# A change to a kernel

A Trainium2 kernel in raw Bass. Each change is traced through the code before it is run; then its result is given, and at the end why.

## The inputs

From the reference program:

~~~python
D_MODEL = 1024
BATCH = 1
SEQ = 512
DEPTH = 2
DEC_BATCH = 1
DEC_SEQ = 64
PAST_LEN = 128
CHUNK = 64
LEFT_CHUNKS = 8
BAND_PAST = LEFT_CHUNKS * CHUNK
BAND = BAND_PAST + CHUNK
N_HEADS = 16
HEAD_DIM = D_MODEL // N_HEADS
REL_CLIP = 128
N_REL = 2 * REL_CLIP + 1
CONV_WIDTH = 31
CONV_STATE = CONV_WIDTH - 1
N_GROUPS = 4
EXPERTS_PER_GROUP = 8
N_EXPERTS = N_GROUPS * EXPERTS_PER_GROUP
TOP_K_IN_GROUP = 2
D_EXPERT = D_MODEL // 4
N_MIXERS = 2
N_ATTN_LAYERS = (DEPTH + 1) // 2
N_CONV_LAYERS = DEPTH // 2
RMS_EPS = 1e-6
LN_EPS = 1e-5
KV_KEEP = min(BAND_PAST, PAST_LEN)
kernel_name = 'streaming_chunkattn_conformerconv_hmoe'
_drawn_inputs = setup_inputs
def setup_inputs(seed: int = 0) -> dict:
    key = jax.random.key(seed)
    ks = jax.random.split(key, 26)
    f32 = jnp.float32
    D = D_MODEL
    A, C, L = N_ATTN_LAYERS, N_CONV_LAYERS, DEPTH
    def nrm(k, shape, scale):
        return jax.random.normal(k, shape, f32) * scale
    return {
        'x_prompt': nrm(ks[0], (BATCH, SEQ, D), 1.0),
        'x_sample': nrm(ks[1], (DEC_BATCH, DEC_SEQ, D), 1.0),
        'cache_attn_k': nrm(ks[2], (A, DEC_BATCH, KV_KEEP, N_HEADS, HEAD_DIM), 1.0),
        'cache_attn_v': nrm(ks[3], (A, DEC_BATCH, KV_KEEP, N_HEADS, HEAD_DIM), 1.0),
        'cache_conv': nrm(ks[4], (C, DEC_BATCH, CONV_STATE, D), 0.5),
        'norm_mix': 1.0 + nrm(ks[5], (L, D), 0.05),
        'norm_ffn': 1.0 + nrm(ks[6], (L, D), 0.05),
        'norm_final': 1.0 + nrm(ks[7], (D,), 0.05),
        'w_qkv': nrm(ks[8], (A, D, 3 * D), D ** -0.5),
        'w_o': nrm(ks[9], (A, D, D), D ** -0.5),
        'rel_table': nrm(ks[10], (A, N_HEADS, N_REL), 0.5),
        'w_pw1': nrm(ks[11], (C, D, 2 * D), D ** -0.5),
        'b_pw1': nrm(ks[12], (C, 2 * D), 0.02),
        'w_dw': nrm(ks[13], (C, CONV_WIDTH, D), CONV_WIDTH ** -0.5),
        'b_dw': nrm(ks[14], (C, D), 0.02),
        'ln_g': 1.0 + nrm(ks[15], (C, D), 0.05),
        'ln_b': nrm(ks[16], (C, D), 0.02),
        'w_pw2': nrm(ks[17], (C, D, D), D ** -0.5),
        'b_pw2': nrm(ks[18], (C, D), 0.02),
        'w_group': nrm(ks[19], (L, D, N_GROUPS), D ** -0.5),
        'b_group': nrm(ks[20], (L, N_GROUPS), 0.01),
        'w_router': nrm(ks[21], (L, D, N_EXPERTS), D ** -0.5),
        'b_router': nrm(ks[22], (L, N_EXPERTS), 0.01),
        'w_gate': nrm(ks[23], (L, N_EXPERTS, D, D_EXPERT), D ** -0.5),
        'w_up': nrm(ks[24], (L, N_EXPERTS, D, D_EXPERT), D ** -0.5),
        'w_down': nrm(ks[25], (L, N_EXPERTS, D_EXPERT, D), D_EXPERT ** -0.5),
    }
def setup_inputs(seed=0):
    import zlib
    import numpy as np
    out = dict(_drawn_inputs(seed))
    spreads = {}
    factors = {'ln_b': 2.939}
    for name, (base, spread) in spreads.items():
        noise = np.random.default_rng([zlib.crc32(name.encode()), seed]).standard_normal(out[name].shape)
        drawn = base * np.exp(spread * noise) if base else spread * noise
        out[name] = __import__('jax').numpy.asarray(drawn.astype(out[name].dtype))
    for name, factor in factors.items():
        out[name] = (out[name] * factor).astype(out[name].dtype)
    return out
~~~

## The kernel

This version passes the check below. Parts that the changes do not touch are left out, as marked.

~~~python
from contextlib import ExitStack
import concourse.bass as bass
from concourse import mybir
F32 = mybir.dt.float32
I32 = mybir.dt.int32
ALU = mybir.AluOpType
ACT = mybir.ActivationFunctionType
AX = mybir.AxisListType
P = 128
ROWS64 = 64
BIG = 3.0e38
class Steps:
    def __init__(self, engine, sem):
        self.engine, self.sem, self.base, self.count = engine, sem, 0, 0
    def done(self, instruction):
        instruction.then_inc(self.sem, 1)
        self.count += 1
        self.engine.wait_ge(self.sem, self.base + self.count)
# ... lines 19 to 28 left out
def encoder(nc, x_prompt, x_sample, cache_attn_k, cache_attn_v, cache_conv,
# ... lines 30 to 33 left out
    SEQ, D = x_prompt.shape[1:]
    DEC = x_sample.shape[1]
    TOKENS = SEQ + DEC
    TILES = SEQ // P + 1
    rows = [P] * (TILES - 1) + [DEC]
    C = D // P
    KEEP, HEADS, HD = cache_attn_k.shape[2:]
# ... lines 41 to 43 left out
    TAPS = w_dw.shape[1]
    STATE = TAPS - 1
# ... lines 46 to 51 left out
    HALF = D // 2
    CAP = P // 2
    EPAIRS = EXPERTS // 2
    MAXQ = (TOKENS - 1) // CAP
    OVER = 2 * ((2 * TOKENS // CAP + 1) // 2)
    OPAIRS = OVER // 2
    RC = GROUPS + EXPERTS
    assert HD == CHUNK == DEC and HEADS * HD == D and KEEP == P and C == 8 and FC == 2
    SCALE = float(HD) ** -0.5
    KCOLS = SEQ + KEEP + DEC
    WIN = 2 * P
    EXT = P - 1 + WIN
    SPAN = STATE + SEQ + STATE + DEC
    OUTS = SPAN - STATE
    COPIES = P // HEADS
    STEPS = TILES
    with ExitStack() as ctx:
# ... lines 69 to 72 left out
        psum = ctx.enter_context(nc.psum_tensor("bank", [P, 8, 512], F32))
        bank = [psum[:, i, :] for i in range(8)]
        bias_rows = nc.dram_tensor("bias_rows", [P, HEADS, EXT], F32).ap()
        SLOTS = (EXPERTS + OVER) * CAP
        x_rows = nc.dram_tensor("x_rows", [TOKENS, D], F32).ap()
# ... lines 78 to 84 left out
        work = sb("work", [P, 5952])
# ... lines 86 to 102 left out
        before = sb("before", [P, TILES, EXPERTS])
# ... lines 104 to 148 left out
        xt = xt_flat[:, 0:C * TOKENS].rearrange("p (c t) -> p c t", c=C)
        xf = xt_flat[:].rearrange("p (j d) -> p j d", j=TILES)
        xf_pc = xt_flat[:].rearrange("p (j q c) -> p j c q", j=TILES, c=C)
        xw = work[:, 0:C * TOKENS].rearrange("p (c t) -> p c t", c=C)
        junk = work[:, C * TOKENS:C * TOKENS + D]
# ... lines 154 to 158 left out
        def cut(flat, sizes):
            out, at = [], 0
            for n in sizes:
                out.append(flat[:, at:at + n])
                at += n
            assert at <= flat.shape[1], (at, flat.shape)
            return out
        W3 = 3 * C * P
        part = cut(ring[:, 0, :], [W3, W3] + [TOKENS + DEC, KCOLS, (TILES + 1) * P] * 2 + [2 * SEQ])
# ... lines 168 to 173 left out
        bias = part[1].rearrange("p (h m) -> p h m", h=HEADS)
# ... lines 175 to 177 left out
        part = cut(work[:], [PROBS * 2 * SEQ, 2 * 2 * P, 2 * P, EXT + 1])
# ... lines 179 to 182 left out
        ot = xn_flat[:, 0:C * TOKENS].rearrange("p (c t) -> p c t", c=C)
# ... lines 184 to 190 left out
        raw, conv_cache = part[0], part[1][0:STATE, :]
# ... lines 192 to 194 left out
        part = cut(work[:], [2 * C * P, 2 * C * P, SPAN, SPAN, TOKENS])
        wp = [part[1 - s].rearrange("p (w c n) -> p w c n", w=2, c=C) for s in range(2)]
        u = part[2:4]
        sig = part[4]
        dw_flat = xn_flat[:, 0:C * TOKENS]
        dw = dw_flat.rearrange("p (c t) -> p c t", c=C)
        w2 = ring[:, 1, 0:C * D].rearrange("p (c n) -> p c n", c=C)
        NV = TAPS + 5
        rest = ring[:, 1, C * D:]
        SIDE = 11
        LAST_SIDE, LAST_PE = 7, 11
        LAST_DVE = LAST_SIDE + LAST_PE
        part = cut(rest, [C * NV, C * STATE, NV, NV, C * 2 * STATE] + [OUTS] * 4)
# ... lines 208 to 210 left out
        cvec = part[2:4]
# ... lines 212 to 214 left out
        GT = TOKENS // 2
        acc_at = C * NV + C * STATE + 2 * NV + C * 2 * STATE
# ... lines 217 to 220 left out
        tails = [a[:, C * TOKENS:C * TOKENS + 4 * P] for a in (xn_flat, xt_flat)] + [diag_flat[:]]
        diag = [tails[k // 4][:, k % 4 * P:(k % 4 + 1) * P] for k in range(LAST_PE)]
        sq = xt_flat[:, 0:C * TOKENS].rearrange("p (c t) -> p c t", c=C)
# ... lines 224 to 228 left out
        dve_steps = sem("dve_steps"); act_steps = sem("act_steps"); pool_steps = sem("pool_steps")
# ... lines 230 to 257 left out
        glu_mm = sem("glu_mm"); sig_done = sem("sig_done"); glu_done = sem("glu_done");
        u_filled = sem("u_filled"); last_done = sem("last_done"); conv_done = sem("conv_done"); prod_done = sem("prod_done"); side_done = sem("side_done")
# ... lines 260 to 265 left out
        def norm_act(act, steps, n, j):
# ... lines 267 to 270 left out
            nc.scalar.activation(ss[0:r, 1, j:j + 1], ss[0:r, 0, j:j + 1], ACT.Sqrt, bias=eps[0:r, :],
                                 scale=1.0 / D).then_inc(rooted, 1)
        def norm_dve(dve, steps, n, j):
# ... lines 274 to 280 left out
            nc.vector.scalar_tensor_tensor(out, x[0:r, j, :], ss[0:r, 2, j:j + 1], gain[0:r, 0, :], ALU.mult,
                                           ALU.mult).then_inc(normed, 1)
        TURN_BANKS = ((0, 1), (2, 7))
        def turn_pe(pe, n, j):
            r, at = rows[j], TILES * n + j
            pe.wait_ge(normed, at + 1)
            if at >= 2:
                pe.wait_ge(turn_ev_a, at - 1)
                pe.wait_ge(turn_ev_d, at - 1)
            src = xf_pc if n % 2 else xn_pc
            for c in range(C):
                b = bank[TURN_BANKS[at % 2][c // 4]]
# ... lines 293 to 295 left out
        def turn_copy(eng, copy, n, j, half, done):
            r, at = rows[j], TILES * n + j
# ... lines 298 to 300 left out
            eng.wait_ge(turned, at + 1)
            src = bank[TURN_BANKS[at % 2][half]][:].rearrange("p (c t) -> p c t", c=4)
# ... lines 303 to 352 left out
        def project_pe(pe, l, act_t, w, ready):
            LAST = TILES - 1
            def half(j, h, between):
                at = 2 * TILES * l + 2 * j + h
                if 2 * j + h >= 2:
                    pe.wait_ge(proj_ev, at - 1)
# ... lines 359 to 370 left out
            def both_halves():
                pe.wait_ge(proj_ev, 2 * TILES * l + 2 * LAST - 1)
                for c in range(C):
# ... lines 374 to 379 left out
                    for h in range(2):
                        mm = nc.tensor.matmul(bank[3][h * DEC:(h + 1) * DEC, :], act_t[:, c, SEQ:TOKENS],
# ... lines 382 to 402 left out
        def project_dve(dve, steps, l, bias_row):
            LAST = TILES - 1
            def add(j, h):
                dve.wait_ge(proj_mm, 2 * TILES * l + 2 * j + h + 1)
                r, cols = rows[j], slice(h * HALF, (h + 1) * HALF)
                src = bank[3][h * DEC:(h + 1) * DEC, :] if j == LAST else bank[h if l == j == 0 else 3 + h][0:r, :]
# ... lines 409 to 444 left out
        def step(t):
            i = t - 1
            if i < 0:
                return None, DEC, KEEP + DEC, SEQ, SEQ
# ... lines 449 to 451 left out
        HT = TOKENS // 2
        def attn_pe(pe):
            def project(n, s, k, piece):
# ... lines 455 to 486 left out
                if piece == "v4":
                    pe.wait_ge(k_ev, 2 * n + 2)
                    for c in range(C // 2):
                        for e in range(2):
                            mm = nc.tensor.matmul(bank[1][e * DEC:(e + 1) * DEC, 0:P], xt_tile(2 * c + e, TILES - 1),
# ... lines 492 to 522 left out
            def values(n, s, k, t):
# ... lines 524 to 526 left out
                if t == 0:
# ... lines 528 to 530 left out
                    for j, m in ((TILES, KEEP), (TILES - 1, DEC)):
                        for h in range(2):
                            hd = slice(h * HD, (h + 1) * HD)
                            at = 0 if j == TILES else DEC
                            mm = nc.tensor.matmul(bank[2][hd, 0:DEC], vv[s][0:m, j, hd], pt[0:m, h, at:at + DEC],
# ... lines 536 to 547 left out
            def key_rows(n, s):
                pe.wait_ge(os_ev, n + 1)
                nc.tensor.transpose(bank[2][:, 0:P], kt[s][:, SEQ - KEEP:SEQ], ident[:, :])
                nc.tensor.transpose(bank[2][0:DEC, P:2 * P], kt[s][:, SEQ:TOKENS], ident[:, :]).then_inc(krow_mm, 1)
# ... lines 552 to 562 left out
            def pair(n, s, k, more):
                s2, k2 = (s + 1) % 2, k + (s + 1) // 2
                def fill(*pieces):
                    if more:
# ... lines 567 to 594 left out
            def first_value(j):
# ... lines 596 to 601 left out
                if last:
                    for c in range(C // 2):
                        for e in range(2):
                            mm = nc.tensor.matmul(bank[4][e * DEC:(e + 1) * DEC, 0:P], xt_tile(2 * c + e, j),
# ... lines 606 to 629 left out
        def attn_act(act, steps):
# ... lines 631 to 633 left out
            def small_copy(n, s):
                act.wait_ge(small_mm, n + 1)
                nc.scalar.copy(kt[s][:, TOKENS:KCOLS], bank[2][:, P:2 * P]).then_inc(small_ev, 1)
            def key_row_copy(n, s, k):
# ... lines 638 to 640 left out
                nc.scalar.copy(k_rows[0:DEC, s, 1, :], bank[2][0:DEC, P:2 * P]).then_inc(krow_ev, 1)
            def exps(n, t):
# ... lines 643 to 645 left out
                for h in range(2):
                    ins = nc.scalar.activation(prob[0:q, b, h, 0:nk], prob[0:q, b, h, 0:nk], ACT.Exp,
                                               bias=soft[0:q, b, 0, h:h + 1], accum_out=soft[0:q, b, 1, h:h + 1])
                ins.then_inc(exped, 1)
            def pt_copy(n, t):
                i, q, nk, q0, k0 = step(t)
                act.wait_ge(pt_mm, n * STEPS + t + PT_LEAD + 1)
                if i is None:
                    nc.scalar.copy(pt[:, :, 0:DEC], psum[:, 5:7, 0:DEC])
                    nc.scalar.copy(pt[0:DEC, :, DEC:2 * DEC], psum[0:DEC, 5:7, DEC:2 * DEC]).then_inc(pt_ev, 1)
                else:
                    nc.scalar.copy(pt[:, :, 0:nk], psum[:, 5:7, 0:nk]).then_inc(pt_ev, 1)
            def pair(n, s, k, more):
                s2 = (s + 1) % 2
                exps(n, 0)
                if more:
                    query_copy(n + 1, s2, 0)
                exps(n, 1)
                if more:
                    query_copy(n + 1, s2, 1)
                for t in range(STEPS):
# ... lines 667 to 671 left out
                    if t == 3 and more:
# ... lines 673 to 688 left out
        def attn_dve(dve, steps):
# ... lines 690 to 697 left out
            def value4_copy(n, s, k, b=1):
                dve.wait_ge(v4_mm, 2 * (n + 1))
                dve.wait_ge(kv_out[s], 64 * k + 16)
                rows4 = vv[s][0:DEC, TILES - 1, :]
                steps.done(V.tensor_copy(rows4, bank[b][DEC:2 * DEC, 0:P]))
                V.tensor_tensor(rows4, rows4, bank[b][0:DEC, 0:P], ALU.add).then_inc(v4_ev, 1)
            def add_bias(n, t):
# ... lines 705 to 710 left out
                here = lambda at, size: bias_pairs[0:q, dyn(n, 1), :, at:at + size].rearrange("p a h m -> p (a h) m")
                if i is None:
                    V.tensor_tensor(prob[0:q, b, :, KEEP:nk], psum[0:q, 3:5, 0:DEC], here(KEEP, DEC), ALU.add)
                    V.tensor_tensor(prob[0:q, b, :, 0:KEEP], psum[0:q, 3:5, DEC:nk], here(0, KEEP),
                                    ALU.add).then_inc(score_free, 1)
                else:
                    near = min(nk, WIN)
                    far = nk - near
                    if far:
                        V.tensor_tensor(prob[0:q, b, :, 0:far], psum[0:q, 3:5, 0:far],
                                        here(0, 1).to_broadcast([q, 2, far]), ALU.add)
                    V.tensor_tensor(prob[0:q, b, :, far:nk], psum[0:q, 3:5, far:nk], here(WIN - near, near),
# ... lines 723 to 725 left out
            def normalise(n, t):
# ... lines 727 to 730 left out
                for h in range(2):
                    ins = V.tensor_scalar(prob[0:q, b, h, 0:nk], prob[0:q, b, h, 0:nk], soft[0:q, b, 2, h:h + 1], None,
                                          ALU.mult)
                ins.then_inc(probs, 1)
            def sample_copy(n):
                dve.wait_ge(os_mm, n + 1)
                V.tensor_copy(xn_flat[:, dyn(n * TOKENS + SEQ, DEC)], bank[2][:, 0:DEC]).then_inc(os_ev, 1)
            def prompt_copy(n):
                dve.wait_ge(op_mm, n + 1)
                V.tensor_copy(xn_flat[:, dyn(n * TOKENS, SEQ)], bank[7][:]).then_inc(op_ev, 1)
            def pair(n, s, k, more):
# ... lines 742 to 744 left out
                for t in range(STEPS):
# ... lines 746 to 750 left out
                    if more and t in (1, 2):
                        key_copy(n + 1, s2, t - 1)
                if more:
# ... lines 754 to 776 left out
        def attn_sync(sp):
# ... lines 778 to 793 left out
            sp.dma_start(bias, bass.AP(bias_rows.tensor, P - 1, [[HEADS * EXT - 1, P], [EXT, HEADS], [1, WIN]])).then_inc(bias_in, 16)
# ... lines 795 to 805 left out
        def attn_pool(pool):
            def store(n, s):
# ... lines 808 to 812 left out
                for src, dst in ((k_rows[0:DEC, s, 1, :], ks_out[0, 0]), (vv[s][0:DEC, TILES - 1, :], vs_out[0, 0])):
                    pool.dma_start(heads2d(dst)[KEEP - DEC:KEEP, cols(n)], src).then_inc(kv_out[s], 16)
            pool.wait_ge(bias_in, 32)
            pool.memset(bias[0:CHUNK, :, WIN - CHUNK:WIN], -BIG).then_inc(bias_masked, 1)
# ... lines 817 to 873 left out
        def choose_dve(dve, steps, l, j, part):
# ... lines 875 to 879 left out
            if part == 0:
# ... lines 881 to 883 left out
                do(V.scalar_tensor_tensor(some[:, 0:GROUPS], lg, t(0), few, ALU.is_equal, ALU.mult))
                do(V.tensor_reduce(t(1), some[:, 0:GROUPS], AX.X, ALU.max))
                do(V.tensor_scalar(pen[0:r, :], few, t(1), -BIG, ALU.not_equal, ALU.mult))
                return
            grouped = lambda a: a.rearrange("p (g e) -> p g e", g=GROUPS)
            if part == 1:
# ... lines 890 to 892 left out
                do(V.scalar_tensor_tensor(some, kept, t(2), down_iota[0:r, :], ALU.is_equal, ALU.mult))
# ... lines 894 to 896 left out
            do(V.scalar_tensor_tensor(second_of, hot[0:r, 0, j, :], -BIG, kept, ALU.mult, ALU.add))
            do(V.tensor_reduce(t(4), second_of, AX.X, ALU.max))
            do(V.scalar_tensor_tensor(some, second_of, t(4), down_iota[0:r, :], ALU.is_equal, ALU.mult))
# ... lines 900 to 909 left out
        def slots_dve(dve, steps, l, j):
            V, do, r = nc.vector, steps.done, rows[j]
            do(V.tensor_scalar(expert_tok[0:r], hot[0:r, :, j, :], token_no[0:r, j:j + 1], None, ALU.mult))
# ... lines 913 to 915 left out
            do(V.tensor_tensor(at_slot[0:r, :, j, :], hot[0:r, :, j, :],
                               rank_sb[0:r, j, :].unsqueeze(1).to_broadcast([r, 2, EXPERTS]), ALU.mult))
# ... lines 918 to 920 left out
        def table_dve(dve, steps, l, j):
            V, do, here = nc.vector, steps.done, bank[5][:, RC:RC + EPAIRS]
            dve.wait_ge(tabbed, 2 * (TILES * l + j + 1))
            if j == 0:
                do(V.tensor_copy(held_tok[:], here))
            else:
                do(V.tensor_tensor(held_tok[:], held_tok[:], here, ALU.add))
            if j == TILES - 1:
                do(V.tensor_scalar(no_tok[:], held_tok[:], 0.0, float(2 * SLOTS), ALU.is_equal, ALU.mult))
# ... lines 930 to 932 left out
        def router_dve(dve, steps, l):
# ... lines 934 to 943 left out
            do(V.scalar_tensor_tensor(shift[:], ends[:, 0:EXPERTS], float(CAP), more_row[:], ALU.mult, ALU.add))
            do(V.tensor_tensor(place[:, 0, :, :], rank, over_tiles(first_row[:]), ALU.add))
            do(V.scalar_tensor_tensor(place[:, 1, :, :], rank, float(CAP), over_tiles(shift[:]), ALU.is_ge, ALU.mult))
            do(V.tensor_tensor(place[:, 0, :, :], place[:, 0, :, :], place[:, 1, :, :], ALU.add))
            do(V.tensor_tensor(at_slot[:], hot[:], place[:, 0, :, :].unsqueeze(1).to_broadcast([P, 2, TILES, EXPERTS]),
                               ALU.mult))
            do(V.tensor_reduce(slot_f[:], at_slot[:], AX.X, ALU.add))
            do(V.tensor_copy(slot[:], slot_f[:]))
            do(V.scalar_tensor_tensor(far_f[:], slot_f[:], float(EXPERTS * CAP), far_row[:, 0:2 * TILES].rearrange(
                "p (k j) -> p k j", k=2), ALU.is_lt, ALU.mult))
# ... lines 954 to 966 left out
            for part, op in ((early_slot, ALU.is_ge), (late_slot, ALU.is_lt)):
                do(V.scalar_tensor_tensor(far_f[:], slot_f[:], float(EARLY_PAIRS * P), far, op, ALU.mult))
# ... lines 969 to 977 left out
            do(V.tensor_tensor(tok[:, 8, :], tok[:, 8, :], tok[:, 7, :], ALU.mult))
            do(V.reciprocal(gate_w[:, 0, :], tok[:, 8, :]))
            do(V.tensor_tensor(gate_w[:, 1, :], gate_w[:, 0, :], tok[:, 6, :], ALU.mult))
        def experts_pool(pool, l):
            def rows_in(local):
                pool.indirect_dma_start(xe[local % 2], None, x_rows, bass.IndirectOffsetOnAxis(tok_at[:, local:local + 1], 0),
                                        bounds_check=TOKENS - 1, oob_is_err=False).then_inc(base.x_in[local % 2], 16)
# ... lines 985 to 1038 left out
        def combine_dve(dve, steps, l, j):
            r = rows[j]
            dve.wait_ge(gathered[j], landed(j, l + 1))
            steps.done(nc.vector.scalar_tensor_tensor(x[0:r, j, :], y_at[0][j][0:r, :], gate_w[0:r, 0, j:j + 1],
                                                      x[0:r, j, :], ALU.mult, ALU.add))
            nc.vector.scalar_tensor_tensor(x[0:r, j, :], y_at[1][j][0:r, :], gate_w[0:r, 1, j:j + 1],
                                           x[0:r, j, :], ALU.mult, ALU.add).then_inc(combined, 1)
# ... lines 1046 to 1055 left out
        def ex_up_pe(pe, m, i, s, g, there, first=False):
# ... lines 1057 to 1060 left out
            for c in range(C):
# ... lines 1062 to 1065 left out
                if first and c + 1 in [end for at, end in FIRST_PARTS[:-1]]:
# ... lines 1067 to 1091 left out
        def ex_hid_dve(dve, m, i, s):
            dve.wait_ge(m.silu, i + 1)
            nc.vector.tensor_tensor(hid, sg, bank[2 + s][:, FE:2 * FE], ALU.mult).then_inc(m.hid, 1)
# ... lines 1095 to 1122 left out
        def experts_pe(pe, l):
# ... lines 1124 to 1127 left out
            def body(i, s, k, local, more):
                ex_up_pe(pe, base, i, s, *gu_slot(l, local), first=local == 0)
                if more:
# ... lines 1131 to 1139 left out
        def experts_act(act, l):
            ex_turn_copy(act, nc.scalar.copy, base, EPAIRS * l, 0, 0, base.xt_ev_a)
            router_act(act, l)
            def body(i, s, k, local, more):
                ex_silu_act(act, base, i, s)
                if more:
# ... lines 1146 to 1154 left out
        def experts_dve(dve, l):
            def body(i, s, k, local, more):
                ex_hid_dve(dve, base, i, s)
                if more:
# ... lines 1159 to 1169 left out
        def gu_load(sp, l, p, which=(0, 1)):
# ... lines 1171 to 1175 left out
        def gu_part(sp, l, p, w, e, at, end):
            s, src = p % GU_SLOTS, (w_gate, w_up)[w]
            sp.dma_start(wgu[s][:, w, e, at:end, :].rearrange("p e c f -> p e (c f)"),
                         src[l, 2 * p + e.start:2 * p + e.stop].rearrange("e (p c) f -> p e c f", c=C)[:, :, at:end, :].rearrange(
# ... lines 1180 to 1207 left out
        def experts_sync(sp, l):
# ... lines 1209 to 1248 left out
            for n, (at, end) in enumerate(FIRST_PARTS):
                if end < C:
                    sp.wait_ge(first_up, (len(FIRST_PARTS) - 1) * l + n + 1)
                else:
                    sp.wait_ge(base.gu_mm, EPAIRS * l + 1)
                for w in range(2):
                    gu_part(sp, l, GU_SLOTS, w, BOTH, at, end)
            sp.wait_ge(far_first, 16 * FAR_FIRST * (l + 1))
            gu_part(sp, l, 2, 1, ONE, UNSHARED, C)
            gu_part(sp, l, 2, 1, OTHER, 0, C)
            sp.dma_start(gain[:, 0, :], broadcast(norm_mix[l + 1] if l + 1 < LAYERS else norm_final)).then_inc(gain_in, 16)
            sp.wait_ge(further_known, 2 * l + 1)
            tiles = sp.value_load(over_total[0:1, 0:1], min_val=0, max_val=OVER)
            count = sp.value_load(over_count[0:1, 0:1], min_val=0, max_val=OPAIRS)
            for local in range(EPAIRS):
                loads(local)
            if l == 0:
                sp.wait_ge(base.gu_mm, EPAIRS - 1)
                conv_small(sp)
            sp.wait_ge(base.dn_mm, EPAIRS * (l + 1) - 1)
            with sp.If(count > 0):
                extra_loads(0)
            sp.wait_ge(base.y_out[0], 16 * (EPAIRS // 2) * (l + 1) + 16)
            sp.sem_inc(extra.y_free, FREE)
            for s in range(2):
                sp.wait_ge(base.y_out[s], 16 * (EPAIRS // 2) * (l + 1) + 16)
            with sp.If(count > 1):
                with sp.Fori(1, count) as o:
                    extra_store(o - 1)
                    extra_loads(o)
            with sp.If(count > 0):
                extra_store(count - 1)
            sp.sem_inc(extra_end, 1)
        def conv_load(sp, cc, s):
            wp1 = w_pw1[0].rearrange("(p c) n -> p c n", c=C)
            for w in range(2):
                sp.dma_start(wp[s][:, w, :, :], wp1[:, :, dyn(w * D + cc * P, P)]).then_inc(wp_in[s], 16)
        def conv_small(sp):
            sp.dma_start(raw[0:TAPS, :], w_dw[0]).then_inc(raw_in, 16)
            for n, row in enumerate((b_dw[0], ln_g[0], ln_b[0], b_pw1[0, 0:D], b_pw1[0, D:2 * D])):
                sp.dma_start(raw[TAPS + n:TAPS + n + 1, :], row.rearrange("(a n) -> a n", a=1)).then_inc(raw_in, 16)
            sp.dma_start(conv_cache, cache_conv[0, 0]).then_inc(rel_in, 16)
        def conv_first(sp):
            sp.wait_ge(gathered[HALF_TILES - 1], landed(HALF_TILES - 1, 1))
            conv_load(sp, 0, 0)
            sp.wait_ge(raw_mm, 2)
            conv_load(sp, 1, 1)
        def conv_sync(sp):
            sp.wait_ge(combined, TILES)
            sp.dma_start(w2, w_pw2[0].rearrange("(c p) n -> p c n", p=P)).then_inc(w2_in, 16)
            first_loads(sp, 1, 0)
            with sp.Fori(0, C // 2 - 1) as it:
                for s in range(2):
                    sp.wait_ge(glu_mm, 4 * it + 2 * s + 2)
                    conv_load(sp, 2 * it + s + 2, s)
        def conv_small_pe(pe):
            pe.wait_ge(raw_in, 16 * 6)
            for c in range(C):
                mm = nc.tensor.transpose(bank[5][:, c * NV:(c + 1) * NV], raw[0:NV, c * P:(c + 1) * P], ident[0:NV, 0:NV])
            mm.then_inc(raw_mm, 1)
            pe.wait_ge(rel_in, 32)
            for c in range(C):
                mm = nc.tensor.transpose(bank[6][:, c * STATE:(c + 1) * STATE], conv_cache[0:STATE, c * P:(c + 1) * P],
                                         ident[0:STATE, 0:STATE])
            mm.then_inc(raw_mm, 1)
        FIRST_GLU = ((3, 4), (2, 7))
        NEXT_GLU = ((0, 1), (2, 3))
        HALF_TILES = (GT + P - 1) // P
        LN_TILES = TILES // 2
        LN_PARTS = ((0, LN_TILES * P), (LN_TILES * P, TOKENS))
        def conv_pe(pe):
            def glu_half(n, s, h, banks, between=lambda: None):
                for w in range(2):
                    for c in range(C):
                        if w == 1 and c == C // 2:
                            between()
                        mm = nc.tensor.matmul(bank[banks[h][w]][:, 0:GT], wp[s][:, w, c, :], xt[:, c, h * GT:(h + 1) * GT],
                                              start=c == 0, stop=c == C - 1)
                mm.then_inc(glu_mm, 1)
            def glu(n, s, k):
# ... lines 1329 to 1335 stand in the diff
                keep_running(4 if j else 10)
                if j == 1:
                    conv_small_pe(pe)
                turn_pe(pe, 2, j)
            pe.wait_ge(turn_ev_a, TILES * 2 + HALF_TILES)
            pe.wait_ge(turn_ev_d, TILES * 2 + HALF_TILES)
            pe.wait_ge(wp_in[0], 32)
            def last_turns():
                for j in range(HALF_TILES, TILES):
                    turn_pe(pe, 2, j)
            glu_half(0, 0, 0, FIRST_GLU, last_turns)
            pe.wait_ge(turn_ev_a, TILES * 3)
            pe.wait_ge(turn_ev_d, TILES * 3)
            glu_half(0, 0, 1, FIRST_GLU)
            with pe.Fori(0, C // 2 - 1) as it:
                for s in range(2):
                    glu(2 * it + s + 1, 1 - s, it + s)
            glu(C - 1, 1, C // 2 - 1)
            def mean(c):
                nc.tensor.matmul(bank[0][:], mean_w[:], dw[:, c, 0:SEQ], start=c == 0, stop=c == C - 1)
                return nc.tensor.matmul(bank[1][:, 0:DEC], mean_w[:], dw[:, c, SEQ:TOKENS], start=c == 0, stop=c == C - 1)
            def last_tap(k):
                t = LAST_SIDE + k
                nc.tensor.matmul(bank[2][:], diag[k], u[1][:, t:t + SEQ], start=k == 0, stop=k == LAST_PE - 1)
                return nc.tensor.matmul(bank[3][:, 0:DEC], diag[k], u[1][:, t + OUTS - DEC:t + OUTS],
                                        start=k == 0, stop=k == LAST_PE - 1)
            pe.wait_ge(glu_done, 2 * C - 1 + GLU_LEAD)
            for c in range(C - 2):
                pe.wait_ge(side_done, SIDE * (c + 1) + SIDE_LEAD)
                mean(c)
            pe.wait_ge(glu_done, 2 * C + GLU_LEAD)
            for k in range(LAST_PE):
                mm = last_tap(k)
            mm.then_inc(mean_mm, 1)
            pe.wait_ge(side_done, SIDE * (C - 1) + SIDE_LEAD)
            mean(C - 2)
            pe.wait_ge(conv_done, C + CONV_LEAD)
            mm = mean(C - 1)
            mm.then_inc(mean_mm, 1)
            pe.wait_ge(last_done, C + FREE)
            for c in range(C):
                mm = nc.tensor.transpose(bank[2 + c // 4][0:2 * STATE, (c % 4) * P:(c % 4 + 1) * P], last_u[:, c, :], ident[:])
            mm.then_inc(last_mm, 1)
            def variance(c, g):
                at, end = LN_PARTS[g]
                return nc.tensor.matmul(bank[6 + g][:, 0:end - at], mean_w[:], sq[:, c, at:end], start=c == 0, stop=c == C - 1)
            for c in range(C):
                pe.wait_ge(sq_done, c + 1)
                mm = variance(c, 0)
                if c < C - 3:
                    variance(c, 1)
            mm.then_inc(var_mm, 1)
            for c in range(C - 3, C):
                mm = variance(c, 1)
            mm.then_inc(var_mm, 1)
            pe.wait_ge(w2_in, 16)
            project_pe(pe, 1, dw, w2, swished)
        def conv_act(act, steps):
            act.wait_ge(raw_mm, 1)
            nc.scalar.copy(chan, bank[5][:, 0:C * NV].rearrange("p (c v) -> p c v", c=C)).then_inc(raw_ev, 1)
            act.wait_ge(raw_mm, 2)
            nc.scalar.copy(state, bank[6][:, 0:C * STATE].rearrange("p (c k) -> p c k", c=C)).then_inc(raw_ev, 1)
            act.wait_ge(raw_ev, 2)
            def fill(n, s):
                act.wait_ge(conv_done, n - 1 + CONV_LEAD)
                nc.scalar.copy(cvec[s], chan_flat[:, dyn(n * NV, NV)])
                nc.scalar.copy(u[s][:, STATE + SEQ:2 * STATE + SEQ],
                               state_flat[:, dyn(n * STATE, STATE)]).then_inc(u_filled, 1)
                act.wait_ge(u_filled, n + 1)
            def gate(n, s, h, banks=NEXT_GLU):
# ... lines 1406 to 1412 stand in the diff
                nc.scalar.copy(last_flat[:, dyn((2 * n + 1) * STATE, STATE)], u[s][:, SPAN - STATE:SPAN]).then_inc(last_done, 1)
            def products(n, s, some):
                for m in some:
                    if m == 0:
                        act.wait_ge(side_done, SIDE * (n - 1) + SIDE_LEAD)
                    else:
                        act.wait_ge(side_done, SIDE * n + (m - 3 if m < 3 else m - 2) + SIDE_LEAD)
                    out = side[s] if m == 0 else prod[turn(s, m)]
                    nc.scalar.activation(out, u[s][:, m:m + OUTS], ACT.Copy, scale=cvec[s][:, m:m + 1]).then_inc(prod_done, 1)
            act.sem_inc(side_done, SIDE_LEAD)
            fill(0, 0)
            for h in range(2):
                gate(0, 0, h, FIRST_GLU)
            def chunk(n, s, more):
                last(n, s)
                if not more:
                    products(n, s, range(LAST_SIDE))
                    return
                products(n, s, range(SIDE // 2))
                fill(n + 1, 1 - s)
                gate(n + 1, 1 - s, 0)
                products(n, s, range(SIDE // 2, SIDE))
                gate(n + 1, 1 - s, 1)
            with act.Fori(0, C // 2 - 1) as it:
                for s in range(2):
                    chunk(2 * it + s, s, True)
            for s in range(2):
                chunk(C - 2 + s, s, s == 0)
            act.wait_ge(last_mm, 1)
            for h in range(2):
                ins = nc.scalar.copy(last_rows[0:2 * STATE, h * HALF:(h + 1) * HALF], bank[2 + h][0:2 * STATE, :])
            ins.then_inc(last_ev, 1)
            for c in range(C):
                act.wait_ge(centred, c + 1)
                nc.scalar.activation(sq[:, c, :], dw[:, c, :], ACT.Square).then_inc(sq_done, 1)
            for g, (at, end) in enumerate(LN_PARTS):
                act.wait_ge(var_mm, g + 1)
                nc.scalar.activation(sig[:, at:end], bank[6 + g][:, 0:end - at], ACT.Sqrt, bias=ln_eps[:]).then_inc(std_done, 1)
            for g, (at, end) in enumerate(LN_PARTS):
                for c in range(C):
# ... lines 1453 to 1472 stand in the diff
                    out = xn_flat[:, dyn(n * TOKENS + at, m)]
                    ins = pool.tensor_tensor(out, out, side[s][:, end - m:end], ALU.add)
                ins.then_inc(side_done, 1)
            with pool.Fori(0, C // 2 - 1) as it:
                for s in range(2):
                    chunk(2 * it + s, s, True)
            for s in range(2):
                chunk(C - 2 + s, s, s == 0)
        def conv_dve(dve, steps):
            V = nc.vector
            dve.sem_inc(conv_done, CONV_LEAD)
            dve.sem_inc(glu_done, GLU_LEAD)
# ... lines 1485 to 1517 stand in the diff
                        for at, end, m in ((0, SEQ, SEQ), (SEQ, OUTS, DEC))]
                for out, cut_, m in outs:
                    ins = V.scalar_tensor_tensor(out, u[s][:, t + cut_.start:t + cut_.stop], w(t), a[:, cut_], ALU.mult, ALU.add)
                steps.done(ins)
                for out, cut_, m in outs:
# ... lines 1523 to 1529 stand in the diff
                for out, cut_, m in outs:
                    ins = V.tensor_tensor(out, out, side[s][:, cut_], ALU.add)
                steps.done(ins)
                dve.wait_ge(mean_mm, 1)
                for (out, cut_, m), b in zip(outs, (2, 3)):
                    ins = V.tensor_tensor(out, out, bank[b][:, 0:m], ALU.add)
                ins.then_inc(conv_done, 1)
            dve.wait_ge(raw_ev, 2)
            for k in range(LAST_PE):
# ... lines 1539 to 1546 stand in the diff
                for s in range(2):
                    taps(2 * it + s, s, True)
            steps.leave(C // 2 - 1, PER)
            for s in range(2):
                taps(C - 2 + s, s, s == 0)
            dve.wait_ge(mean_mm, 2)
            for c in range(C):
                V.tensor_tensor(dw[:, c, 0:SEQ], dw[:, c, 0:SEQ], bank[0][:], ALU.subtract)
                V.tensor_tensor(dw[:, c, SEQ:TOKENS], dw[:, c, SEQ:TOKENS], bank[1][:, 0:DEC], ALU.subtract).then_inc(centred, 1)
            for g, (at, end) in enumerate(LN_PARTS):
                dve.wait_ge(std_done, g + 1)
                steps.done(V.reciprocal(sig[:, at:end], sig[:, at:end]))
                for c in range(C):
                    V.tensor_tensor(dw[:, c, at:end], dw[:, c, at:end], sig[:, at:end], ALU.mult).then_inc(scaled, 1)
            dve.wait_ge(b2_in, 16)
            project_dve(dve, steps, 1, b2)
        CONSTS = 5
        block = ctx.enter_context(nc.Block())
        @block.sync
        def _(sp):
            sp.dma_start(rel_sb[:, P - 1:P - 1 + WIN],
                         rel_rev[0, :, 0:WIN].unsqueeze(0).to_broadcast([COPIES, HEADS, WIN])).then_inc(rel_in, 16)
            for j in range(TILES):
                src = x_prompt[0, j * P:(j + 1) * P, :] if j < TILES - 1 else x_sample[0]
                sp.dma_start(x[0:rows[j], j, :], src).then_inc(x_in[j], 16)
                if j == 0:
                    sp.dma_start(gain[:, 0, :], broadcast(norm_mix[0])).then_inc(gain_in, 16)
            attn_sync(sp)
            for l in range(LAYERS):
                if l == 1:
                    conv_first(sp)
                sp.wait_ge(normed, TILES * (2 * l + 1))
                sp.dma_start(gain[:, 0, :], broadcast(norm_ffn[l])).then_inc(gain_in, 16)
                for src, dst in ((w_group[l], router_w[:, :, 0:GROUPS]), (w_router[l], router_w[:, :, GROUPS:RC])):
                    sp.dma_start(dst, src.rearrange("(p c) n -> p c n", c=C)).then_inc(small_in, 16)
                for src, dst in ((b_group[l], router_b[:, 0:GROUPS]), (b_router[l], router_b[:, GROUPS:RC])):
                    sp.dma_start(dst, broadcast(src)).then_inc(small_in, 16)
                if l == 1:
                    conv_sync(sp)
                    sp.wait_ge(conv_done, C + CONV_LEAD)
                    sp.dma_start(b2, broadcast(b_pw2[0])).then_inc(b2_in, 16)
                    sp.wait_ge(last_ev, 1)
                    sp.dma_start(cp_out[0, 0], last_rows[0:STATE, :]).then_inc(out_done, 16)
                    sp.dma_start(cs_out[0, 0], last_rows[STATE:2 * STATE, :]).then_inc(out_done, 16)
                    sp.wait_ge(out_done, 32)
                if l == 0:
                    first_loads(sp, l, 0)
                first_loads(sp, l, 1)
                experts_sync(sp, l)
            for j in range(TILES):
                sp.wait_ge(normed, TILES * 2 * LAYERS + j + 1)
                dst = y_prompt[0, j * P:(j + 1) * P, :] if j < TILES - 1 else y_sample[0]
                sp.dma_start(dst, xn[0:rows[j], j, :]).then_inc(out_done, 16)
            sp.wait_ge(out_done, 16 * (TILES + 2))
        @block.gpsimd
        def _(pool):
            steps = Steps(pool, pool_steps)
            steps.done(pool.memset(eps[:], 1e-6))
            steps.done(pool.memset(ln_eps[:], 1e-5))
            pool.sem_inc(consts, 1)
            for t, fill, cmp, pat, mult, b in ((ident, 1.0, ALU.not_equal, [[-1, P]], 1, 0),):
                steps.done(pool.memset(t[:], 0.0))
                pool.affine_select(out=t[:], in_=t[:], compare_op=cmp, fill=fill, base=b, pattern=pat,
                                   channel_multiplier=mult).then_inc(consts, 1)
            pool.wait_ge(rel_in, 16)
            pool.tensor_copy(rel_sb[:, 0:P - 1], rel_sb[:, P - 1:P].to_broadcast([P, P - 1])).then_inc(rel_ext, 1)
            steps.done(pool.memset(ones[:], 1.0))
            steps.done(pool.affine_select(out=lower[:], in_=ones[:], compare_op=ALU.is_gt, fill=0.0, base=0,
                                          pattern=[[1, P]], channel_multiplier=-1))
            steps.done(pool.memset(mean_w[:], 1.0 / D))
            steps.done(pool.memset(gain[:, 1, :], 0.0))
            for s in range(2):
                steps.done(pool.memset(qt[s][:, TOKENS:TOKENS + DEC], 0.0))
            steps.done(pool.memset(logits[:], 0.0))
            steps.done(pool.iota(down_i[:], [[-1, EXPERTS]], base=EXPERTS, channel_multiplier=0))
            steps.done(pool.iota(up_i[:], [[1, CAP]], base=0, channel_multiplier=0))
            steps.done(pool.tensor_copy(r_iota[:], up_i[:]))
            steps.done(pool.iota(tok_at[:], [[P, EPAIRS]], base=0, channel_multiplier=1))
            steps.done(pool.tensor_copy(slot_no[:], tok_at[:]))
            steps.done(pool.tensor_scalar(token_no[:], tok_at[:, 0:TILES], 1.0, None, ALU.add))
            steps.done(pool.tensor_copy(down_iota[:], down_i[:]))
            steps.done(pool.tensor_copy(orow[:], up_i[:, 0:OVER]))
            steps.done(pool.tensor_scalar(first_row[:], up_i[:, 0:EXPERTS], float(CAP), None, ALU.mult))
            steps.done(pool.tensor_scalar(more_row[:], down_iota[:], -1.0, float(CAP), ALU.add, ALU.mult))
            steps.done(pool.tensor_scalar(qrow[:], orow[:, 1:1 + MAXQ], float(CAP), None, ALU.mult))
# ... lines 1632 to 1636 left out
            pool.dma_start(heads2d(ks_out[0, 0])[0:KEEP - DEC, :], heads2d(cache_attn_k[0, 0])[DEC:KEEP, :]).then_inc(kv_out[0], 16)
            pool.dma_start(heads2d(vs_out[0, 0])[0:KEEP - DEC, :], heads2d(cache_attn_v[0, 0])[DEC:KEEP, :]).then_inc(kv_out[1], 16)
# ... lines 1639 to 1710 left out
~~~

## The check

Each version is built for the chip and then run in the instruction-level simulator with its race detector on. The run must end, and the outputs must be finite and agree with the reference within bounds. A version can fail by a data race, a semaphore race, a deadlock, NaN or inf, wrong values, a read of memory that it has not written, or a refusal by the build. The simulator fills memory that was never written with NaN and refuses most reads of bytes that still belong to an earlier tile.

## Change 1, to the kernel above

~~~diff
--- before.py
+++ after.py
@@ -1329,7 +1329,7 @@
                 for h in range(2):
                     if h == 0:
                         pe.wait_ge(wp_in[s], 32 * (k + 1))
-                    pe.wait_ge(glu_done, 2 * n + h - 1 + GLU_LEAD)
+                    pe.wait_ge(sig_done, 2 * n + h - 1)
                     glu_half(n, s, h, NEXT_GLU)
             pe.wait_ge(combined, 1)
             for j in range(HALF_TILES):
@@ -1406,7 +1406,11 @@
                 act.wait_ge(glu_mm, 2 * n + h + 1)
                 act.wait_ge(glu_done, 2 * n + h - 1 + GLU_LEAD)
                 nc.scalar.activation(sig[:, h * GT:(h + 1) * GT], bank[banks[h][1]][:, 0:GT], ACT.Sigmoid,
-                                     bias=cvec[s][:, TAPS + 4:TAPS + 5]).then_inc(sig_done, 1)
+                                     bias=cvec[s][:, TAPS + 4:TAPS + 5])
+                for out, at, end in U_PARTS[h]:
+                    ins = nc.scalar.activation(u[s][:, out:out + end - at], bank[banks[h][0]][:, at - h * GT:end - h * GT],
+                                               ACT.Identity, bias=cvec[s][:, TAPS + 3:TAPS + 4])
+                ins.then_inc(sig_done, 1)
             def last(n, s):
                 act.wait_ge(glu_done, 2 * n + 2 + GLU_LEAD)
                 nc.scalar.copy(last_flat[:, dyn(2 * n * STATE, STATE)], u[s][:, SEQ:SEQ + STATE])
@@ -1453,20 +1457,32 @@
                     act.wait_ge(scaled, C * g + c + 1)
                     nc.scalar.activation(dw[:, c, at:end], dw[:, c, at:end], ACT.Silu, bias=chan[:, c, TAPS + 2:TAPS + 3],
                                          scale=chan[:, c, TAPS + 1:TAPS + 2]).then_inc(swished, 1)
+        U_PARTS = (((STATE, 0, GT),), ((STATE + GT, GT, SEQ), (SPAN - DEC, SEQ, TOKENS)))
         CONV_LEAD = 2
         GLU_LEAD = 2
         PROD_LEAD = SIDE_LEAD = 2 * SIDE
         def turn(s, m):
             return (s * (SIDE - 1) + m - 1) % 2
         def conv_pool(pool):
+            def gated(n, s, h):
+                pool.wait_ge(sig_done, 2 * n + h + 1)
+                for out, at, end in U_PARTS[h]:
+                    here = u[s][:, out:out + end - at]
+                    ins = pool.tensor_tensor(here, here, sig[:, at:end], ALU.mult)
+                ins.then_inc(glu_done, 1)
+            for h in range(2):
+                gated(0, 0, h)
             def chunk(n, s, more):
                 for m in range(1, SIDE if more else LAST_SIDE):
                     if m > 1:
                         pool.wait_ge(side_done, SIDE * n + m - 1 + SIDE_LEAD)
                     pool.wait_ge(prod_done, SIDE * n + m + 1 + PROD_LEAD)
                     pool.tensor_tensor(side[s], side[s], prod[turn(s, m)], ALU.add).then_inc(side_done, 1)
+                    if more and m == SIDE // 2 + 1:
+                        gated(n + 1, 1 - s, 0)
                 if not more:
                     return
+                gated(n + 1, 1 - s, 1)
                 pool.wait_ge(side_done, SIDE * n + SIDE - 1 + SIDE_LEAD)
                 pool.wait_ge(conv_done, n + 1 + CONV_LEAD)
                 for at, end, m in ((0, SEQ, SEQ), (SEQ, OUTS, DEC)):
@@ -1485,33 +1501,18 @@
             dve.sem_inc(prod_done, PROD_LEAD)
             for s in range(2):
                 steps.done(V.memset(u[s][:, 0:STATE], 0.0))
-            def gated(n, s, h, banks=NEXT_GLU):
-                a = cvec[s][:, TAPS + 3:TAPS + 4]
-                if h == 0:
-                    dve.wait_ge(u_filled, n + 1)
-                    dve.wait_ge(prod_done, SIDE * (n - 1) + PROD_LEAD)
-                dve.wait_ge(sig_done, 2 * n + h + 1)
-                if h == 0:
-                    V.scalar_tensor_tensor(u[s][:, STATE:STATE + GT], bank[banks[0][0]][:, 0:GT], a, sig[:, 0:GT],
-                                           ALU.add, ALU.mult).then_inc(glu_done, 1)
-                    return
-                V.scalar_tensor_tensor(u[s][:, STATE + GT:STATE + SEQ], bank[banks[1][0]][:, 0:SEQ - GT], a, sig[:, GT:SEQ], ALU.add,
-                                       ALU.mult)
-                V.scalar_tensor_tensor(u[s][:, SPAN - DEC:SPAN], bank[banks[1][0]][:, SEQ - GT:GT], a, sig[:, SEQ:TOKENS],
-                                       ALU.add, ALU.mult).then_inc(glu_done, 1)
-                dve.wait_ge(glu_done, 2 * n + 2 + GLU_LEAD)
             def taps(n, s, more):
                 first = SIDE if more else LAST_DVE
                 w = lambda t: cvec[s][:, t:t + 1]
                 src = lambda t: u[s][:, t:t + OUTS]
+                dve.wait_ge(u_filled, n + 1)
+                dve.wait_ge(glu_done, 2 * n + 2 + GLU_LEAD)
                 dve.wait_ge(conv_done, n + CONV_LEAD)
                 steps.done(V.tensor_scalar(acc[0], src(first), w(first), cvec[s][:, TAPS:TAPS + 1], ALU.mult, ALU.add))
                 steps.behind(V.tensor_scalar(acc[1], src(first + 1), w(first + 1), None, ALU.mult))
                 for t in range(first + 2, TAPS - 1):
                     a = acc[(t - first) % 2]
                     steps.behind(V.scalar_tensor_tensor(a, src(t), w(t), a, ALU.mult, ALU.add))
-                    if more and t == (SIDE + TAPS) // 2:
-                        gated(n + 1, 1 - s, 0)
                 t, left = TAPS - 1, acc[(TAPS - 2 - first) % 2]
                 a = acc[(t - first) % 2]
                 outs = [(xn_flat[:, dyn(n * TOKENS + at, m)], slice(end - m, end), m)
@@ -1523,7 +1524,6 @@
                     ins = V.tensor_tensor(out, out, left[:, cut_], ALU.add)
                 if more:
                     ins.then_inc(conv_done, 1)
-                    gated(n + 1, 1 - s, 1)
                     return
                 steps.done(ins)
                 dve.wait_ge(side_done, SIDE * n + LAST_SIDE - 1 + SIDE_LEAD)
@@ -1539,8 +1539,6 @@
                 t = LAST_SIDE + k
                 ins = V.tensor_scalar(diag[k], ident[:], chan[:, C - 1, t:t + 1], None, ALU.mult)
             steps.done(ins)
-            for h in range(2):
-                gated(0, 0, h, FIRST_GLU)
             PER = 2 * (TAPS - SIDE)
             with dve.Fori(0, C // 2 - 1) as it:
                 steps.enter(it, PER)
~~~

### Trace

1. The diff in order:
 - `glu` in `conv_pe`: the bank-reuse wait moves from `glu_done` to `sig_done`. Banks are 0/1 and 2/3.
 - `gate` in `conv_act`: Sigmoid into `sig` loses its increment. One or two Identity activations write `u[s]` from the linear bank, and the last increments `sig_done`.
 - `U_PARTS` is added. `conv_pool` gains `gated`, which multiplies `u[s]` by `sig` and increments `glu_done`. It is called twice up front, after m = 6, and after the m loop.
 - `conv_dve`: its `gated` and all its calls go. `taps` gains waits on `u_filled` and `glu_done`.

2. PE bank reuse. The wait is `sig_done >= 2*n + h - 1`, without the lead because `sig_done` has none. For n=1, h=0 it needs 1 (banks 0/1). For n=1, h=1 it needs 2 (banks 2/3), and bank 3 was last read by half 0 and bank 2 by half 1, both counted. For n=4, h=0 it needs 7, so half 6 (n=3, h=0) has left banks 0/1. The increment sits on the last Identity, behind Sigmoid on ScalarE, whose queue the Trainium skill ("TensorE: Matmul & The Clock Gate") calls strict FIFO. Both bank reads are covered. At n=7, h=1 it needs 14, so half 13 is out. This closes.

3. Shapes. GT = 288 and SPAN = 30+512+30+64 = 636. Half 0 writes u[30:318] from bank columns 0:288. Half 1 writes u[318:542] from columns 0:224 and u[572:636] from 224:288. These match the removed DVE slices. Pool touches only `u` and `sig`, both SBUF, so the ban on GpSimd in PSUM is kept. Identity takes a [P,1] bias from `cvec[s]`, written in `fill` and fenced by `act.wait_ge(u_filled, n + 1)`.

4. `sig` reuse. ACT waits `glu_done >= 2n+h-1+2`, so half 2n+h-2 has been multiplied on Pool before the same half of `sig` is overwritten. At n=1, h=0 this is 3: the lead of 2 plus Pool's half 0. This closes.

5. `u` reuse. ACT now writes `u[1-s]` for chunk n+1. Before that, `fill(n+1, 1-s)` waits `conv_done >= n + CONV_LEAD`, so n chunks of DVE taps are finished, the last being n-1, the previous user of that slot. Products of n-1 ran earlier on ACT and their results were consumed by Pool's adds. This closes.

6. Can the new Pool order deadlock?
 - In chunk 0 ACT does `last`, products 0..4, `fill(1)` (conv_done >= 2, met by the lead), `gate(1,0)`, products 5..10, `gate(1,1)`.
 - Pool's add m=6 needs `prod_done` 7+22, which comes after `gate(1,0)`. Then `gated(1,1,0)` needs sig_done 3, already given.
 - Product 10 needs side_done 8+22, and Pool reaches add 8 without waiting on any later gate.
 - `gated(1,1,1)` needs sig_done 4, and ACT reaches it with glu_done >= 4 already met.
 - The DVE taps wait for glu_done 4 in chunk 0 and 6 in chunk 1, all reachable. At n=7 the target is 18 = 2+16, the full count.
 No cycle is found.

7. `glu_done` is now raised by DVE (lead 2) and by Pool. Could Pool's increment come ahead of the lead? ACT's first gate waits `glu_done >= 1`, which only DVE's lead can supply. Then sig_done 1 releases Pool. The lead is therefore ordered before all of Pool's increments.

8. What went with the removed DVE block? DVE starts with the leads, then `steps.done(V.memset(u[s][:, 0:STATE], 0.0))` for both slots. Previously DVE's `gated(0, 0, h, FIRST_GLU)` came after those memsets in program order, and its `glu_done` increments therefore published both the u body and the zero prefix. Now `glu_done` comes from Pool. Who orders the prefix before its first reader?

9. The first reader is ACT in chunk 0. `products` with m=0 reads `u[0][:, 0:0+OUTS]`, with OUTS = 606, so columns 0:30 are included. The waits before it on ACT, besides `u_filled` in `fill(0,0)`, which ACT itself raises, are:
 - `raw_mm` and `raw_ev`: PE and ACT.
 - `conv_done >= 1` in `fill(0,0)`: DVE's lead, issued before the memset.
 - `glu_mm` 1 and 2: PE. PE waited for the turn copies through `turn_ev_d`, which belong to the turn stage. No printed `conv_dve` line after the memsets raises it.
 - `glu_done` 1 and 2: met by DVE's lead, also issued before the memset.
 - `glu_done >= 4` in `last(0,0)`: Pool's two increments. Pool's `gated` waits only for `sig_done`, from ACT.
 - `side_done >= -11+22 = 11`: ACT's own lead.
 None of these follows the memset. `steps.done` makes DVE wait on its own step semaphore, and no printed wait by another engine reads it.

10. Does a later DVE signal help? DVE's next cross-engine increment is `conv_done` at the end of taps(0), long after ACT has read the prefix. The waits added to `taps` make DVE wait for others and publish nothing. Products m=1 and m=2 (side_done 20 and 21, both covered by the lead) also read the prefix unordered. For `u[1]`, the reads in chunk 1 follow `gate(1,*)`. By then `fill(1)` needs only `conv_done >= 2`, the lead again, so products(1, m=0) is also not ordered behind a DVE signal past the memset, unless through Pool. Pool waits `conv_done >= 0+1+2 = 3` at the end of chunk 0 and then increments side_done to 33. Product m=0 of chunk 1 waits `side_done >= 22`, which does not require that. The slot 0 case is enough.

11. `prod_done` has a weaker form of the same loss. DVE's lead of 22 is issued after the `glu_done` lead, so nothing orders it before ACT's first increment. Pool's first wait is 0+1+1+22 = 24. ACT can give at most 3 before Pool's first add, so the value still needs the lead. The increments from two engines are unordered, but this begins only when product m=0 completes, after its unordered read.

12. Likely timing: in `conv_dve` DVE has only its leads to raise before the memset, so the memset would normally land well before ACT's product. Values may well be right, and NaN is unlikely. A detector working from semaphore order still sees a DVE write and an ACT read of u[0][:, 0:30] with no chain between them.

13. PE's late `last_tap` reads `u[1]` columns from 7. It waits on glu_done 18, and Pool reached those increments after waiting on conv_done from DVE taps, so prefix and `diag` are ordered there. This closes.

14. Weighing: bank reuse, `sig` reuse, shapes and progress all hold. The lost edge from DVE's memset of the left padding to ACT's first product holds on every schedule and is met first. The unordered `prod_done` lead comes second. The forecast is a data race on `u[0][:, 0:STATE]`.

Verdict before the run: it fails with a data race (chance of passing: 6 in 100).

### Result

The version failed with a data race.

~~~text
RaceCondition: Single-core race (core 0)
READ(work) without proper synchronization with prior op WRITE(work) which is DVE instruction #553, but this READ is only synchronized with DVE instructions through #552.
Prior Instruction I-3753 : DVE Memset out=[dt.float32@work_set+4096:[[5952, 128], [1, 30]]] mode=Const constant=0  update:S[dve_steps]++1
Current Instruction I-2173 : ACT Activation wait:S[side_done]>=R[Activation_tmp_2170] out=[dt.float32@ring_set+21560:[[24576, 128], [1, 606]]] in=[dt.float32@work_set+4096:[[5952, 128], [1, 606]], 0, dt.float32@ring_set+21008:[[24576, 128], [1, 1]], 0] func=ActivationFunctionType.Copy  update:S[prod_done]++1
~~~

## Trying a fix

Step 9 found it: DVE #553 is the memset of `u[0][:, 0:STATE]` at `work` column 4096; the 606-wide ACT Copy is `products` m=0. Raising `conv_done`'s lead after both memsets and the `prod_done` lead orders `fill`, and also mends step 11's slip.

~~~diff
--- before.py
+++ after.py
@@ -1497,9 +1497,9 @@
         def conv_dve(dve, steps):
             V = nc.vector
-            dve.sem_inc(conv_done, CONV_LEAD)
             dve.sem_inc(glu_done, GLU_LEAD)
             dve.sem_inc(prod_done, PROD_LEAD)
             for s in range(2):
                 steps.done(V.memset(u[s][:, 0:STATE], 0.0))
+            dve.sem_inc(conv_done, CONV_LEAD)
             def taps(n, s, more):
                 first = SIDE if more else LAST_DVE
~~~

`fill(0, 0)` waits for `conv_done >= 1`, which only the moved lead can supply, and `steps.done` has by then waited for both memsets. Both prefixes and the other two DVE leads therefore precede every gate and product. No count changes, and the memsets wait for no other engine, so no cycle appears. The remaining risk is a second race in left-out lines, where a buffer relied on the removed DVE `gated`; the printed chains close. Chance of passing: 87 in 100.

The patched version passed the check.

The run confirms that holding back `conv_done`'s lead cures the race in the simulator; the patched version was not run on a chip. All of change 1 stays. `fill(0, 0)` now also waits for the memset of slot 1, sooner than the first reader of that prefix needs it. The `prod_done` lead is ordered by the same hunk. The printed lines show no further place to mend.

## Why change 1 failed

The deciding rule is in the Trainium skill ("Trainium Architecture — The Big Picture"): engines run in parallel, and only semaphores order them. Before the change, DVE's `gated(0, 0, h, FIRST_GLU)` followed the memsets, so its `glu_done` increments covered them for ACT's wait in `last(0, 0)`. `steps.done` makes only DVE wait. A chip has the same gap: a late memset would feed stale padding into the convolution, though DVE would probably run early (not run).

The trace in hindsight. The forecast was right. Steps 8 and 9 decided it, and the message names exactly that write and the m=0 read. The result settles less about step 11, the `prod_done` lead raised by DVE beside ACT's increments: the first run stopped before it could matter, and the patched version orders that lead ahead of ACT's first product. Step 10's slot 1 case was not reported either, because the run stopped at slot 0; the patched version orders both slots. In the failing run the memset was the prior instruction; by what margin it would normally land early, as step 12 estimates, no run shows.

To carry over. When a producer's work and its semaphore increments move to another engine, list every other write, read or increment of the old engine that those increments also ordered, such as one-time padding memsets, and find an ordered signal for each engine that depends on it. A lead that is raised only once those writes have completed can be that signal, where the reader's wait cannot pass without it.
